# A change to a kernel

A Trainium2 kernel in raw Bass. Each change is traced through the code before it is run; then its result is given, and at the end why.

## The inputs

From the reference program:

~~~python
D_MODEL = 1024
BATCH = 1
SEQ = 256
DEPTH = 2
N_A_LAYERS = DEPTH // 2
N_B_LAYERS = DEPTH - N_A_LAYERS
RMS_EPS = 1e-6
RET_HEADS = D_MODEL // 256
RET_QK_DIM = D_MODEL // RET_HEADS
RET_V_DIM = 2 * D_MODEL // RET_HEADS
RET_IN_WIDTH = 6 * D_MODEL
RET_CHUNK = 128
RET_ROT_BASE = 10000.0
GN_EPS = 1e-6
ATT_HEADS = 16
ATT_HEAD_DIM = D_MODEL // ATT_HEADS
DIL_GROUPS = ((128, 1), (512, 4), (2048, 16))
N_GROUPS = 3
ATT_BLOCK = 128
ROPE_THETA = 500000.0
ROPE_DIMS = ATT_HEAD_DIM // 4
Q_WIDTH = N_GROUPS * ATT_HEADS * ATT_HEAD_DIM
D_FF = 2816
CONV_WIDTH = 3
MEM_LEN = 256
EPS = 1e-6
GLA_HEADS = 4
GLA_DV = 96
GLA_DK = 48
GLA_QK = GLA_HEADS * GLA_DK
GLA_WIDTH = GLA_HEADS * GLA_DV
GLA_GATE_RANK = 16
GLA_TAU = 16.0
GLA_CHUNK = 64
CONV_WIDTH_2 = 256
CONV_K = 3
MLA_HEADS = 6
MLA_NOPE = 64
MLA_ROPE = 32
MLA_V = 64
MLA_Q_RANK = 256
MLA_KV_RANK = 256
MLA_WIDTH = MLA_HEADS * MLA_V
ROPE_BASE = 10000.0
Q_BLOCK = 128
D_MIX = GLA_WIDTH + CONV_WIDTH_2 + MLA_WIDTH
def setup_inputs(seed=0):
    out = dict(first_inputs(seed))
    for name, value in second_inputs(seed + 1).items():
        if name != "x":
            out[name + "_2"] = value
    return out
def setup_inputs(seed=0):
    import zlib
    import numpy as np
    out = dict(_drawn_inputs(seed))
    spreads = {}
    factors = {'kv_norm': 3.264,
     'norm_ffn_post': 2.89,
     'ffn_conv_b': 2.833,
     'norm_mix_2': 4.492,
     'gla_b_gate_2': 44.078,
     'gla_norm_2': 64.0,
     'mla_q_norm_2': 8.0,
     'mla_kv_norm_2': 8.0,
     'norm_xattn_2': 29.041,
     'norm_mem_2': 27.652,
     'norm_final_2': 7.945}
    for name, (base, spread) in spreads.items():
        noise = np.random.default_rng([zlib.crc32(name.encode()), seed]).standard_normal(out[name].shape)
        drawn = base * np.exp(spread * noise) if base else spread * noise
        out[name] = __import__('jax').numpy.asarray(drawn.astype(out[name].dtype))
    for name, factor in factors.items():
        out[name] = (out[name] * factor).astype(out[name].dtype)
    return out
~~~

## The kernel

This version passes the check below. Parts that the changes do not touch are left out, as marked.

~~~python
from contextlib import ExitStack
import numpy as np
import concourse.bass as bass
from concourse import mybir
ALU = mybir.AluOpType
ACT = mybir.ActivationFunctionType
F32 = mybir.dt.float32
F32R = mybir.dt.float32r
I32 = mybir.dt.int32
AX_X = mybir.AxisListType.X
P = 128
SEQ = 256
NT = SEQ // P
D = 1024
KD = D // P
DEPTH = 2
RET_HEADS, RET_QK, RET_V = 4, 256, 512
RET_KT = RET_HEADS * RET_V // P
ATT_HEADS, ATT_HD, GROUPS = 16, 64, ((128, 1), (512, 4), (2048, 16))
# ... lines 20 to 30 stand in the diff
FF_TILES = D_FF // P
UPS = FF_TILES // 2
ROPE_AT, MEM_AT = 4, UPS - 3
MEM_LEN = 256
GLA_H, GLA_DK, GLA_DV, GLA_C, GLA_RANK, GLA_TAU = 4, 48, 96, 64, 16, 16.0
# ... lines 36 to 40 left out
MQK = NOPE + MROPE
# ... lines 42 to 49 left out
NEG = -1.0e30
SPLITS = (GQK, GQK, GV, GLA_RANK, GV, CONV, CONV, CONV, CONV, RANK, RANK, MROPE, MLA_W)
CUT = np.cumsum((0,) + SPLITS)
# ... lines 53 to 57 left out
def weight_blocks():
    r = np.arange
    blocks = []
# ... lines 61 to 65 left out
    def ffn(layer):
        for i in range(FF_TILES):
            cols = np.concatenate([r(P) + i * P + half * D_FF for half in range(2)])
            blocks.append(("block", "ffn_w_up", layer, cols, r(KD)))
            if i % 2 and i > 1:
                blocks.append(("out", "ffn_w_down", layer, r(D), r(2) + i - 3))
        blocks.append(("out", "ffn_w_down", layer, r(D), r(2) + 2 * (UPS - 1)))
# ... lines 73 to 81 stand in the diff
    part = lambda *ps: np.concatenate([r(CUT[p], CUT[p + 1]) for p in ps])
    pairs = lambda p, q: np.concatenate([r(P) + CUT[s] + u * P for u in range(2) for s in (p, q)])
    mem = r(MEM_H * MEM_HD)
    for l in range(DEPTH):
        blocks.append(("block", "mem_wk_2", l, mem, r(KD)))
        for cols in (part(9, 10), part(0, 1, 3), part(2)):
            blocks.append(("block", "w_in_2", l, cols, r(KD)))
# ... lines 89 to 92 left out
        for cols in (part(11, 12), part(4), pairs(5, 7), pairs(6, 8)):
# ... lines 94 to 101 left out
    chunks, starts, at = [], [], 0
    for kind, name, layer, cols, ks in weight_blocks():
# ... lines 104 to 109 left out
COLS = {}
# ... lines 111 to 115 left out
    COLS[_name] = _at
    _at += _n
NCOLS = _at
def shape_tables():
# ... lines 120 to 122 left out
    ident = np.eye(P, dtype=f)
    log_gamma = np.log(f(1.0) - f(2.0) ** (f(-5.0) - np.arange(RET_HEADS, dtype=f))).astype(f)
    diff = (np.arange(SEQ)[None, :] - tok[:, None]).astype(f)
    decay = [np.where(diff >= 0, np.exp(np.maximum(diff, 0) * g), 0).astype(f) * f(RET_QK ** -0.5) for g in log_gamma]
    inv = (f(1.0) / (f(10000.0) ** np.linspace(0.0, 1.0, RET_QK // 2, dtype=f))).astype(f)
# ... lines 128 to 141 stand in the diff
        t = np.concatenate([t, t], axis=1).astype(f)[place].reshape(NT, P, 1, ROPE_DIMS)
        return np.broadcast_to(t, (NT, P, ITEMS, ROPE_DIMS)).transpose(1, 0, 2, 3).reshape(P, -1)
    dil = np.concatenate(masks + [by_token(np.cos(ang)), by_token(np.sin(ang))], axis=1)
    causal = [np.where((tok[:, None] + qt * P) >= np.arange((qt + 1) * P)[None, :], f(0), f(NEG)).astype(f) for qt in range(NT)]
    same = (tok[:, None] // GLA_C) == (tok[None, :] // GLA_C)
    upto = (same & (tok[:, None] <= tok[None, :])).astype(f)
    after = (same & (tok[:, None] > tok[None, :])).astype(f)
# ... lines 149 to 151 left out
def hybrid_stack(nc, x_in, wstream, cols_d, rows_in, gate_in, mem_in, pos_in, ident_d, ret_in, dil_in, sec_in, out):
    chunks, starts, _ = chunk_plan()
# ... lines 154 to 156 left out
    with ctx:
        def sb(name, shape, dt=F32):
            return ctx.enter_context(nc.sbuf_tensor(name, shape, dt))
        def sem(name):
            return ctx.enter_context(nc.semaphore(name))
# ... lines 162 to 167 left out
        ahi, alo = ahl[:, :, 0, :], ahl[:, :, 1, :]
        bhi = sb("bhi", [P, 2 * KD, SEQ], F32R)
        blo = sb("blo", [P, 2 * KD, SEQ], F32R)
        ident = sb("ident", [P, P])
        cols = sb("cols", [P, NCOLS])
# ... lines 173 to 190 left out
        x_sq, x_rstd, ph_rstd = stat[:, 78:80], stat[:, 80:82], stat[:, 82:84]
# ... lines 192 to 196 left out
        pair = ctx.enter_context(nc.psum_tensor("pair", [P, 2, 2, 512], F32))
        bank = ctx.enter_context(nc.psum_tensor("bank", [P, 4, 512], F32))
# ... lines 199 to 224 left out
        d_v = [cut(1536 + i * 768, NT, PW) for i in range(2)]
        d_t = cut(3072, ITEMS, SEQ)
        d_p = [cut(4608 + i * NT * DIL_W, NT * DIL_W) for i in range(2)]
        d_pt = [cut(6912 + i * NT * DIL_W, NT * DIL_W) for i in range(2)]
# ... lines 229 to 231 left out
        d_mask = tables[:, 0:NT * DIL_W]
# ... lines 233 to 257 left out
        upto, after = tables[:, 384:512], tables[:, 512:640]
# ... lines 259 to 280 left out
        drained_a = [sem(f"drained_by_act{i}") for i in range(2)]
# ... lines 282 to 290 left out
        dve_step, act_step = sem("dve_step"), sem("act_step")
# ... lines 292 to 299 left out
        max_ready, exp_done, p_turned = sem("max_ready"), sem("exp_done"), sem("p_turned")
        pt_act, pt_dve = sem("pt_by_act"), sem("pt_by_dve")
# ... lines 302 to 311 left out
        q_hi, q_lo = sem("q_hi"), sem("q_lo")
        o_split = sem("o_split")
# ... lines 314 to 324 left out
            def at(self, what):
                return self.n.get(what, 0)
            def next_block(self, reader):
                p = self.block % 2
                before = dict(self.by[p])
                self.block += 1
                self.by[p][reader] += 1
                return p, self.by[p][reader], before
        def part_count(c, at):
            return sum(len(ps) - 1 for ps in FIRST_PARTS[:c]) + FIRST_PARTS[c].index(at) + 1
# ... lines 335 to 338 left out
        post_scratch = cut(10000, NT, D)
        LAST = ATT_HEADS - 1
# ... lines 341 to 346 stand in the diff
            return 0 if h == MEM_H - 1 else 3
        def mix_base(l):
            return RET_HEADS + (l + 1) * MLA_H + l * MEM_H
        block = ctx.enter_context(nc.Block())
        @block.sync
        def _(sp):
            sp.dma_start(ident[:, :], ident_d).then_inc(ident_in, 16)
# ... lines 354 to 356 left out
            for c, cuts in enumerate(FIRST_PARTS):
                src = wstream[starts[c]:starts[c] + P * width[c]].rearrange("(p n) -> p n", p=P)
                for a, b in zip(cuts, cuts[1:]):
                    sp.dma_start(raw[:, c, a:b], src[:, a:b]).then_inc(w_landed[c] if b == CW else part_in[n], 16)
                    n += 1
            def load(c, ahead=0, offset=0):
                if c >= RAW:
                    sp.wait_ge(lo_ready, ahead + (c - RAW + 1))
                src = wstream[bass.ds(offset + starts[c], P * width[c])].rearrange("(p n) -> p n", p=P)
                sp.dma_start(raw[:, c % RAW, 0:width[c]], src).then_inc(w_landed[c % RAW], 16)
            for c in range(len(FIRST_PARTS), RAW):
                load(c)
            sp.dma_start(cols[:, DEPTH * KD:], cols_d[:, DEPTH * KD:]).then_inc(cols_in_sem, 16)
# ... lines 370 to 390 left out
        def _(pool):
# ... lines 392 to 465 left out
            for l in range(DEPTH):
# ... lines 467 to 473 left out
                for f in range(2):
                    pool.tensor_scalar(c_o[:, f, :], c_u[:, f, :], cols[:, cw + f * 3 + 2:cw + f * 3 + 3], None, ALU.mult).then_inc(conv_pool, 1)
# ... lines 476 to 497 left out
        def _(pe):
            w = Walk()
            def product(out_ap, lhi, llo, rhi, rlo, first, last):
                pe.matmul(out_ap, lhi, rhi, start=first, stop=False, skip_group_check=True)
                pe.matmul(out_ap, lhi, rlo, start=False, stop=False, skip_group_check=True)
                return pe.matmul(out_ap, llo, rhi, start=False, stop=last, skip_group_check=True)
            def begin_block(reader):
                p, _, before = w.next_block(reader)
                if before["a"]:
                    pe.wait_ge(drained_a[p], before["a"])
                if before["v"]:
                    pe.wait_ge(drained_v[p], before["v"])
# ... lines 510 to 518 stand in the diff
                    c = w.chunk
                    pe.wait_ge(lo_ready, c + 1)
                    slot = c % RING
                    for step, s in (("high", 0), ("high", 1), ("low", 0), ("high", 2), ("low", 1), ("high", 3), ("low", 2), ("low", 3)):
                        k = 4 * half + s
                        (high_row if step == "high" else low_row)(k)
                        sl = slice(s * wd, (s + 1) * wd)
                        for t in range(NT):
                            o = pair[:, p, t, 0:wd]
                            if step == "high":
                                pe.matmul(o, tile(bhi[:, k, :], t), whi[:, slot, sl], start=k == 0, stop=False, skip_group_check=True)
                                pe.matmul(o, tile(bhi[:, k, :], t), wlo[:, slot, sl], start=False, stop=False, skip_group_check=True)
                            else:
                                mm = pe.matmul(o, tile(blo[:, k, :], t), whi[:, slot, sl], start=False, stop=k == KD - 1, skip_group_check=True)
                        if step == "high" and k == 1:
                            last_turned()
                    mm.then_inc(chunk_used, 1)
                    w.chunk += 1
            def tokens(reader, hi, lo, k0=0, lhs_ready=None, between=(), tile=in_order):
                p = begin_block(reader)
                name, layer, cs, ks = chunks[w.chunk]
                wd = len(cs)
                left = (KD if len(ks) == 4 else len(ks))
                k = 0
                between = list(between)
                while k < left:
                    c = w.chunk
                    pe.wait_ge(lo_ready, c + 1)
                    slot = c % RING
                    for s in range(len(ks)):
                        if lhs_ready is not None and s % 2 == 0:
                            lhs_ready(k, k + 2)
                        sl = slice(s * wd, (s + 1) * wd)
                        for t in range(NT):
                            mm = product(pair[:, p, t, 0:wd], tile(hi[:, k0 + k, :], t), tile(lo[:, k0 + k, :], t),
                                         whi[:, slot, sl], wlo[:, slot, sl], k == 0, k == left - 1)
                        k += 1
                        if s == len(ks) - 1:
                            mm.then_inc(chunk_used, 1)
                        if s % 2 and between:
                            between.pop(0)()
                    w.chunk += 1
            def features(reader, hi, lo, k0=0, lhs_ready=None, between=()):
                p = begin_block(reader)
                between = list(between)
# ... lines 564 to 597 left out
            def up_tile(held=None, between=(), merged=True):
                p = begin_block("v")
                between = list(between)
# ... lines 601 to 668 left out
            def summed_in_pairs(second_free=None):
                into, sums_read[:] = [], []
                for t in range(NT):
                    if t and second_free is not None:
                        p, _, earlier = w.next_block("v")
# ... lines 674 to 757 left out
            def spread_rows():
                pe.wait_ge(x_rstd_ready, w.up("x_rstd", NT))
                for t in range(NT):
                    mm = pe.matmul(bank[:, 0, t * P:(t + 1) * P], x_rstd[:, t:t + 1].to_broadcast([P, P]), ident[:, :], start=True, stop=True)
                mm.then_inc(rstd_spread, 1)
                w.up("spread")
# ... lines 764 to 774 stand in the diff
            for _ in range(WARM_UP):
                pe.matmul(bank[:, 0, 0:P], xn[:, 0, 0:P], xn[:, 0, 0:P], start=True, stop=True)
# ... lines 777 to 790 left out
            def ret_mix(h):
                pe.wait_ge(masked, 2 * (h + 1))
                pe.wait_ge(drained_a[r_vpair[h][0]], r_vpair[h][1])
# ... lines 794 to 826 left out
            def ffn(l):
                held = []
# ... lines 829 to 844 left out
            def dil_turn(b):
                pe.wait_ge(roped, 4 * (b + 1))
                if b:
                    pe.wait_ge(pt_act, 2 * b)
                    pe.wait_ge(pt_dve, 2 * b)
                for r in range(3):
                    for i in range(2):
                        src, tile = (d_k, 2 * r + i) if 2 * r + i < 3 else (d_q, 2 * r + i - 3)
                        for t in range(NT):
# ... lines 854 to 861 stand in the diff
                if h == 0:
                    pe.wait_ge(qk_out, 3 * (b + 1))
                elif n < LAST:
                    pe.wait_ge(pt_act, n)
                    pe.wait_ge(pt_dve, n)
# ... lines 867 to 879 stand in the diff
                pe.wait_ge(p_weighed, 2 * (n + 1))
                for s in range(0, NT * DIL_W, P):
                    mm = pe.transpose(dil_banks(n)[:, s:s + P], d_p[n % 2][:, s:s + P], ident[:, :])
                mm.then_inc(p_turned, 1)
            def dil_mix(b):
                pe.wait_ge(pt_act, 2 * (b + 1))
                pe.wait_ge(pt_dve, 2 * (b + 1))
                pe.wait_ge(drained_a[d_vpair[b][0]], d_vpair[b][1])
# ... lines 888 to 901 stand in the diff
            pe.wait_ge(post_ready, 2 + 4)
            held = []
            turn_rows(added, (0, 2, 0), aside, held)
            d_vpair = {}
            for b in range(PAIRS):
# ... lines 907 to 914 left out
                    at[9] = lambda c=c: dil_scores(c, 1)
                if b >= 2:
                    at[0] = lambda c=b - 2: dil_pturn(c, 1)
# ... lines 918 to 932 stand in the diff
            steps = [lambda: dil_pturn(c - 1, 1), lambda: (dil_mix(c - 1), dil_turn(c)), lambda: (dil_scores(c, 0), dil_scores(c, 1)),
                     nothing]
            for i in range(2):
                pe.wait_ge(o_split, 2 * (i + 1))
                to_model(bhi, blo, (KD + 2 * i, KD + 2 * i + 1), i == 0, False, into, steps[2 * i:2 * i + 2],
# ... lines 938 to 946 left out
            pe.wait_ge(o_split, 6)
# ... lines 948 to 954 left out
            pe.wait_ge(o_split, 7)
# ... lines 956 to 960 left out
            pe.wait_ge(o_split, 8)
# ... lines 962 to 972 left out
            for l in range(DEPTH):
# ... lines 974 to 1006 left out
                def gla_sums():
# ... lines 1008 to 1011 left out
                    for h in range(GLA_H):
                        for i, c in enumerate((1, 2)):
                            rows = slice((c % 2) * GLA_C, (c % 2 + 1) * GLA_C)
# ... lines 1015 to 1235 left out
        def _(act):
# ... lines 1237 to 1241 left out
            def first_hi(c, i):
# ... lines 1243 to 1246 left out
                if b == CW:
                    act.wait_ge(part_hi, part_count(c, a))
                    act.activation(warm, half[:, 0:1], ACT.Copy).then_inc(hi_ready, 1)
            def split_hi(c):
                while split[0] <= min(c + RING, NCH - 1):
# ... lines 1252 to 1255 left out
                    act.activation(whi[:, n % RING, 0:width[n]], raw[:, n % RAW, 0:width[n]], ACT.Copy).then_inc(hi_ready, 1)
# ... lines 1257 to 1275 left out
            def post_squares(in_pairs=False):
# ... lines 1277 to 1279 left out
                for t, sums in enumerate((first, last)):
                    for nb in range(2):
                        if t and nb:
                            act.wait_ge(chunk_used, w.chunk)
                        else:
# ... lines 1285 to 1303 stand in the diff
                if scale is None:
                    ins = act.activation(dst, pair[:, p, :, 0:wd], func)
                else:
                    for t in range(NT):
                        ins = act.activation(dst[:, t, :], pair[:, p, t, 0:wd], func, scale=scale[:, t:t + 1])
                ins.then_inc(drained_a[p], 1)
            def spread_row(squared=False):
                act.wait_ge(rstd_spread, w.up("spread"))
                if squared:
                    act.activation(rstd_sq, bank[:, 0, 0:SEQ], ACT.Square).then_inc(act_step, 1)
                act.activation(rstd_row[:, :], bank[:, 0, 0:SEQ], ACT.Copy).then_inc(spread_out, 1)
            def x_scale_ready():
                act.wait_ge(x_rstd_ready, w.up("x_rstd", NT))
# ... lines 1317 to 1331 left out
            def ret_out(h):
                k0 = 4 * h
# ... lines 1334 to 1362 left out
            def mem_out(l, half):
                p, n, _ = w.next_block("v")
# ... lines 1365 to 1378 left out
            def ffn(l):
# ... lines 1380 to 1386 left out
                for i in range(FF_TILES):
                    j = i // 2
                    passed()
                    p, n, _ = w.next_block("v")
# ... lines 1391 to 1396 left out
                    elif i < FF_TILES - 1:
                        at = fc + i * 4
                        act.wait_ge(gate_scaled, w.up("gate"))
                        act.activation(f_conv[i % 2], f_gate[i % 2], ACT.Identity,
                                       bias=cols[:, at + 3:at + 4], scale=cols[:, at + 2:at + 3]).then_inc(conv_base, 1)
# ... lines 1402 to 1427 left out
                        mem_out(0, 1)
                        catch_up()
# ... lines 1430 to 1441 stand in the diff
            row_squares(added)
            def qk_copy(b):
                for r in range(3):
                    act.wait_ge(qk_turned, 3 * b + r + 1)
                    act.activation(d_t[:, 2 * r:2 * r + 2, :], bank[:, r, :], ACT.Copy).then_inc(qk_out, 1)
            def dil_exp(b, h):
# ... lines 1448 to 1450 left out
                for qt, sl in enumerate((slice(0, DIL_W), slice(DIL_W, 2 * DIL_W))):
                    act.activation(d_p[n % 2][:, sl], d_p[n % 2][:, sl], ACT.Exp, bias=shift[:, qt:qt + 1],
                                   scale=ATT_HD ** -0.5, accum_out=total[:, qt:qt + 1]).then_inc(exp_done, 1)
            def dil_pt(b, h):
# ... lines 1455 to 1460 stand in the diff
                    dil_pt(b - 2, 1)
                used(1)
# ... lines 1463 to 1465 left out
                if b == 0:
                    used(1)
                    act.wait_ge(rstd_spread, w.up("spread"))
                    act.activation(ph_rstd, bank[:, 0, 0:NT], ACT.Copy).then_inc(spread_out, 1)
                    act.wait_ge(spread_out, w.at("spread"))
                read_block(d_k, PW, scale=ph_rstd)
                if b:
                    dil_exp(c, 0)
# ... lines 1474 to 1480 stand in the diff
                if b:
                    dil_exp(c, 1)
                passed()
                read_block(d_q, PW, scale=ph_rstd)
# ... lines 1485 to 1499 left out
            def summed(t):
                if t == 1:
                    w.chunk += 1
                p, n, _ = w.next_block("v")
                act.wait_ge(drained_v[p], n)
            for l in range(DEPTH):
# ... lines 1506 to 1511 left out
                p, n, _ = w.next_block("a")
                act.activation(e_kT.rearrange("p (a b) m -> p a (b m)", a=2), pair[:, p, :, :], ACT.Copy).then_inc(drained_a[p], 1)
# ... lines 1514 to 1519 left out
                p, n, _ = w.next_block("v")
# ... lines 1521 to 1552 left out
                p, n, _ = w.next_block("a")
# ... lines 1554 to 1577 left out
                p, n, _ = w.next_block("a")
# ... lines 1579 to 1638 left out
                p, n, _ = w.next_block("v")
# ... lines 1640 to 1653 left out
                p, n, _ = w.next_block("a")
                act.activation(e_v[:, :, 0:2 * MEM_HD], pair[:, p, :, 0:2 * MEM_HD], ACT.Copy).then_inc(drained_a[p], 1)
                catch_up()
                p, n, _ = w.next_block("a")
# ... lines 1658 to 1690 left out
                p, n, _ = w.next_block("a")
# ... lines 1692 to 1706 left out
            act.activation(post_scratch[:, 0, :], x[:, 0, :], ACT.Square, scale=D ** -0.5, accum_out=x_sq[:, 0:1]).then_inc(x_ssq, 1)
            act.wait_ge(x_half, 4 * 3 + 2 * DEPTH)
            act.activation(post_scratch[:, 1, 0:D // 2], x[:, 1, 0:D // 2], ACT.Square, scale=D ** -0.5, accum_out=sq_sum[:, 0:1]).then_inc(x_ssq, 1)
            summed(1)
            act.activation(post_scratch[:, 1, D // 2:D], x[:, 1, D // 2:D], ACT.Square, scale=D ** -0.5, accum_out=sq_sum[:, 1:2]).then_inc(x_ssq, 1)
            act.wait_ge(gained, 1)
            act.wait_ge(x_rstd_ready, w.up("x_rstd", NT))
            act.activation(xn[:, 1, 0:D // 2], xn[:, 1, 0:D // 2], ACT.Copy, scale=x_rstd[:, 1:2]).then_inc(scaled, 1)
# ... lines 1715 to 1717 left out
        def _(dve):
            w = Walk()
            split = [len(FIRST_PARTS)]
            def split_lo(c):
                while split[0] <= min(c + RING, NCH - 1):
                    n = split[0]
                    dve.wait_ge(hi_ready, n + 1)
                    dve.tensor_tensor(wlo[:, n % RING, 0:width[n]], raw[:, n % RAW, 0:width[n]],
                                      whi[:, n % RING, 0:width[n]].bitcast(F32), ALU.subtract).then_inc(lo_ready, 1)
# ... lines 1727 to 1735 left out
            def catch_up():
                split_lo(w.chunk - 1)
# ... lines 1738 to 1759 stand in the diff
                gains = gain_row[:, :].rearrange("p (n c) -> p n c", n=2)
                xg = xn[:, :, :].rearrange("p t (n c) -> p t n c", n=2)
                sums, done = [], []
                for t in range(NT):
                    if in_pairs:
                        p, n, _ = w.next_block("v")
                        sums.append(pair[:, p, :, :])
                        done.append((drained_v[p], n))
# ... lines 1768 to 1778 left out
                dve.wait_ge(gain_in, 16 * w.up("gain"))
# ... lines 1780 to 1795 left out
            def add_product():
                xh = x[:, :, :].rearrange("p t (n c) -> p t n c", n=2)
                p, n, _ = w.next_block("v")
                dve.wait_ge(half_summed, w.up("half", 2))
                dve.tensor_tensor(xh[:, 0, :, :], xh[:, 0, :, :], pair[:, p, :, :], ALU.add).then_inc(drained_v[p], 1)
                p, n, _ = w.next_block("v")
# ... lines 1802 to 1809 left out
            def mem_out(l, half):
                p, n, _ = w.next_block("v")
# ... lines 1812 to 1844 left out
            def rotate(h):
                p, n, _ = w.next_block("v")
# ... lines 1847 to 1886 left out
            for h in range(RET_HEADS):
# ... lines 1888 to 1904 left out
                p, n, _ = w.next_block("a")
# ... lines 1906 to 1937 left out
            def ffn(l):
# ... lines 1939 to 1944 left out
                for i in range(FF_TILES):
                    passed()
                    p, n, _ = w.next_block("v")
# ... lines 1948 to 1967 left out
                    dve.scalar_tensor_tensor(cv[:, 2:SEQ], gate[:, 0:SEQ - 2], cols[:, at:at + 1], cv[:, 2:SEQ], ALU.mult, ALU.add).then_inc(conv_done, 1)
# ... lines 1969 to 1986 left out
                    elif i % 2 and i > 1:
                        used(1)
# ... lines 1989 to 2000 stand in the diff
                dve.tensor_tensor(d_rc, v[:, :, 0:ROPE_DIMS], dcos, ALU.mult).then_inc(dve_step, 1)
                dve.tensor_tensor(d_rs, v[:, :, 0:ROPE_DIMS], dsin, ALU.mult).then_inc(dve_step, 1)
                dve.wait_ge(dve_step, w.up("step", 2))
                h = ROPE_DIMS // 2
                dve.tensor_tensor(v[:, :, 0:h], d_rc[:, :, 0:h], d_rs[:, :, h:2 * h], ALU.subtract).then_inc(roped, 1)
                dve.tensor_tensor(v[:, :, h:2 * h], d_rc[:, :, h:2 * h], d_rs[:, :, 0:h], ALU.add).then_inc(roped, 1)
            top, top_neg = mx, nmx
            def softmax_max(src, mask, dst, parts, scale, n, prior, own=None):
                mx, nmx = own or (top, top_neg)
                dve.wait_ge(scored, RET_HEADS + n + 1)
                if n and own is None:
                    dve.wait_ge(exp_done, 2 * n)
                if prior:
                    dve.wait_ge(p_turned, prior)
                for more, qt, s, m in parts:
                    if more and qt == 0:
                        dve.wait_ge(dve_step, w.at("step"))
                    dve.tensor_tensor_reduce(dst[:, m], src[:, s], mask[:, m], 1.0, mx[:, qt:qt + 1] if more else -3.0e38,
                                             ALU.add, ALU.max, mx[:, qt:qt + 1]).then_inc(dve_step, 1)
                    w.up("step")
                dve.wait_ge(dve_step, w.at("step"))
# ... lines 2022 to 2029 stand in the diff
                dve.wait_ge(p_turned, n + 1)
                if n >= 2:
                    dve.wait_ge(pair_mixed, b)
                dve.tensor_copy(d_pt[n % 2][:, DIL_W:2 * DIL_W], dil_banks(n)[:, DIL_W:2 * DIL_W]).then_inc(pt_dve, 1)
            def dil_weigh(b, h):
                n = 2 * b + h
                dve.wait_ge(exp_done, 2 * (n + 1))
                if n:
                    dve.wait_ge(p_weighed, 2 * n)
                step(dve.reciprocal(rden, last_den if n == LAST else den))
                for t in range(NT):
                    sl = slice(t * DIL_W, (t + 1) * DIL_W)
                    dve.tensor_scalar(d_p[n % 2][:, sl], d_p[n % 2][:, sl], rden[:, t:t + 1], None, ALU.mult).then_inc(p_weighed, 1)
# ... lines 2043 to 2053 stand in the diff
                    dil_pt(b - 2, 1)
                used(1)
                used(1)
                p, n, _ = w.next_block("a")
# ... lines 2058 to 2074 left out
                p, n, _ = w.next_block("a")
# ... lines 2076 to 2094 left out
            for l in range(DEPTH):
# ... lines 2096 to 2105 left out
                p, n, _ = w.next_block("v")
# ... lines 2107 to 2141 left out
                p, n, _ = w.next_block("v")
# ... lines 2143 to 2359 left out
def kernel(**inputs):
# ... lines 2361 to 2365 left out
    for (name, layer, cs, ks), at in zip(chunks, starts):
# ... lines 2367 to 2374 left out
    cols = np.concatenate([tile(a["norm_mix_pre"]), tile(a["kv_norm"]), tile(a["norm_ffn_pre"]), tile(a["ret_gn_gain"]),
                           tile(a["norm_mix_2"]), tile(a["norm_xattn_2"]), tile(a["norm_mem_2"]), tile(gla),
                           tile(a["mla_q_norm_2"]), tile(a["mla_kv_norm_2"]), ff, cw], axis=1)
    post, ffp = a["norm_mix_post"], a["norm_ffn_post"]
    rows = np.stack([post[0], ffp[0], post[1], ffp[1], a["norm_final_2"]])
    gate = np.concatenate([a["gla_w_gate_2"], a["gla_b_gate_2"][:, None, :]], axis=1).transpose(1, 0, 2).reshape(GLA_RANK + 1, -1)
    ident, ret, dil, sec = shape_tables()
# ... lines 2382 to 2385 left out
    args = [nc.dram_tensor(k, v.shape, mybir.dt.from_np(v.dtype), kind="ExternalInput").ap() for k, v in arrays.items()]
    args.append(nc.dram_tensor("out_d", (SEQ, D), F32, kind="ExternalOutput").ap())
# ... lines 2388 to 2390 left out
~~~

## The check

Each version is built for the chip and then run in the instruction-level simulator with its race detector on. The run must end, and the outputs must be finite and agree with the reference within bounds. A version can fail by a data race, a semaphore race, a deadlock, NaN or inf, wrong values, a read of memory that it has not written, or a refusal by the build. The simulator fills memory that was never written with NaN and refuses most reads of bytes that still belong to an earlier tile.

## Change 1, to the kernel above

~~~diff
--- before.py
+++ after.py
@@ -20,11 +20,12 @@
 NG = len(GROUPS)
 ROPE_DIMS = ATT_HD // 4
 PAIRS = ATT_HEADS // 2
-ORDER = (0, 2, 1)
 PLACES = ((0, 0), (0, 1), (1, 1), (0, 2), (1, 2), (1, 0))
-assert all(d == 1 or d % NT == 0 for w, d in GROUPS)
-DIL_KEYS = tuple(SEQ if d == 1 else P for w, d in GROUPS)
-DIL_W = sum(DIL_KEYS)
+CLASSES = 2 * NT
+CLS = SEQ // CLASSES
+assert all(d == 1 or d % CLASSES == 0 for w, d in GROUPS)
+DIL_W = SEQ + 2 * CLS
+V_PLACES = tuple((h, g) for g in range(NG) for h in range(2))
 PW = 2 * NG * ATT_HD
 ITEMS = 2 * NG
 D_FF = 2816
@@ -73,9 +74,10 @@
     ffn(0)
     gw = ATT_HEADS * ATT_HD
     for b in range(PAIRS):
-        cols = np.concatenate([r(ATT_HD) + g * gw + (2 * b + h) * ATT_HD for h, g in PLACES])
+        at = lambda places: np.concatenate([r(ATT_HD) + g * gw + (2 * b + h) * ATT_HD for h, g in places])
+        cols = at(PLACES)
         blocks.append(("block", "att_w_kv", None, cols, r(KD)))
-        blocks.append(("block", "att_w_kv", None, cols + NG * gw, r(KD)))
+        blocks.append(("block", "att_w_kv", None, at(V_PLACES) + NG * gw, r(KD)))
         blocks.append(("block", "att_w_q", 0, cols, r(KD)))
     blocks.append(("out", "att_w_o", 0, r(D), r(KD)))
     ffn(1)
@@ -128,14 +130,17 @@
     ang = (n.astype(f)[None, :] * inv[:, None]).astype(f).astype(np.float64)
     cos, sin = np.cos(ang).astype(f), np.sin(ang).astype(f)
     ret = np.concatenate(decay + [cos, cos, sin, sin], axis=1)
-    place = np.concatenate([n[t::NT] for t in range(NT)])
+    classes = [[n[2 * t + c::CLASSES] for c in range(2)] for t in range(NT)]
+    place = np.concatenate([keys for halves in classes for keys in halves])
+    def mask(g, queries, keys):
+        window, dil = GROUPS[g]
+        dist = queries[:, None] - keys[None, :]
+        return np.where((dist >= 0) & (dist % dil == 0) & (dist <= window), f(0), f(NEG)).astype(f)
     masks = []
     for qt in range(NT):
-        for g in ORDER:
-            window, dil = GROUPS[g]
-            keys = place if DIL_KEYS[g] == SEQ else place[qt * P:(qt + 1) * P]
-            dist = place[qt * P:(qt + 1) * P, None] - keys[None, :]
-            masks.append(np.where((dist >= 0) & (dist % dil == 0) & (dist <= window), f(0), f(NEG)).astype(f))
+        masks.append(mask(0, place[qt * P:(qt + 1) * P], place))
+        masks.append(np.concatenate([np.concatenate([mask(g, own, own) for g in ((1, 2), (2, 1))[c]], axis=1)
+                                     for c, own in enumerate(classes[qt])], axis=0))
     inv = (f(500000.0) ** (-np.arange(0, ROPE_DIMS, 2, dtype=f) / f(ROPE_DIMS))).astype(f)
     ang = (n.astype(f)[:, None] * inv[None, :]).astype(f).astype(np.float64)
     def by_token(t):
@@ -341,6 +346,10 @@
         def dil_banks(n):
             b = 2 if n == LAST else 0
             return bank[:, b:b + 2, :].rearrange("p a b -> p (a b)")
+        def in_place(rows):
+            return rows.rearrange("p (r j) -> p r j", r=CLASSES)
+        def by_class(rows):
+            return rows.rearrange("p (j r) -> p r j", r=CLASSES)
         def mixed_bank(b):
             return bank[:, 0 if b == PAIRS - 1 else 3, 0:SEQ]
         def mix_bank(h):
@@ -510,9 +519,7 @@
                 return p
             def in_order(rows, t):
                 return rows[:, t * P:(t + 1) * P]
-            def by_phase(rows, t):
-                return rows.rearrange("p (j t) -> p j t", t=NT)[:, :, t]
-            def first_tokens(reader, last_turned, tile):
+            def first_tokens(reader, last_turned, tile=in_order):
                 p = begin_block(reader)
                 wd = len(chunks[w.chunk][2])
                 for half in range(2):
@@ -764,11 +771,13 @@
             def spread_phases():
                 pe.wait_ge(q_lo, 2)
                 pe.wait_ge(x_rstd_ready, w.up("x_rstd", NT))
-                phase = ident[:, :].rearrange("p (j t) -> p j t", t=NT)
+                of_class = ident[:, :].rearrange("p (j r) -> p j r", r=CLASSES)
                 for t in range(NT):
-                    rows = slice(t * P // NT, (t + 1) * P // NT)
-                    for f in range(NT):
-                        mm = pe.matmul(bank[rows, 0, f:f + 1], phase[:, :, f], x_rstd[:, t:t + 1], start=True, stop=True)
+                    for c in range(2):
+                        for part in range(NT):
+                            rows = slice(c * CLS + part * CLS // NT, c * CLS + (part + 1) * CLS // NT)
+                            mm = pe.matmul(bank[rows, 0, t:t + 1], of_class[:, :, 2 * t + c], x_rstd[:, part:part + 1], start=True, stop=True,
+                                           tile_position=(0, rows.start))
                 mm.then_inc(rstd_spread, 1)
                 w.up("spread")
             pe.wait_ge(seeded, 1)
@@ -854,8 +863,6 @@
                             mm = pe.transpose(bank[:, r, (i * NT + t) * P:(i * NT + t + 1) * P],
                                               src[:, t, tile * P:(tile + 1) * P], ident[:, :])
                     mm.then_inc(qk_turned, 1)
-            def spot(g, qt):
-                return qt * SEQ + (0, 512 + P, 512)[g]
             def dil_scores(b, h):
                 n = 2 * b + h
                 flat = dil_banks(n)
@@ -867,13 +874,18 @@
                 else:
                     pe.wait_ge(o_split, b)
                 for qt in range(NT):
-                    for g in range(NG):
-                        i = PLACES.index((h, g))
-                        rows = slice((i % 2) * ATT_HD, (i % 2 + 1) * ATT_HD)
-                        nk = DIL_KEYS[g]
-                        k0 = 0 if nk == SEQ else qt * P
-                        mm = pe.matmul(flat[:, spot(g, qt):spot(g, qt) + nk], d_t[rows, 3 + i // 2, qt * P:(qt + 1) * P],
-                                       d_t[rows, i // 2, k0:k0 + nk], start=True, stop=True)
+                    i = PLACES.index((h, 0))
+                    rows = slice((i % 2) * ATT_HD, (i % 2 + 1) * ATT_HD)
+                    pe.matmul(flat[:, qt * 512:qt * 512 + SEQ], d_t[rows, 3 + i // 2, qt * P:(qt + 1) * P], d_t[rows, i // 2, :],
+                              start=True, stop=True)
+                    for side in range(2):
+                        for c in range(2):
+                            i = PLACES.index((h, ((1, 2), (2, 1))[c][side]))
+                            rows = slice((i % 2) * ATT_HD, (i % 2 + 1) * ATT_HD)
+                            own = slice(qt * P + c * CLS, qt * P + (c + 1) * CLS)
+                            at = qt * 512 + SEQ + side * CLS
+                            mm = pe.matmul(flat[c * CLS:(c + 1) * CLS, at:at + CLS], d_t[rows, 3 + i // 2, own], d_t[rows, i // 2, own],
+                                           start=True, stop=True)
                 mm.then_inc(scored, 1)
             def dil_pturn(b, h):
                 n = 2 * b + h
@@ -888,14 +900,19 @@
                 if b and b < PAIRS - 1:
                     pe.wait_ge(o_split, b)
                 v = d_v[b % 2]
-                todo = [(0, kt, kt, range(NT)) for kt in range(NT)] + [(g, NT + a, qt, (qt,)) for a, g in enumerate(ORDER[1:]) for qt in range(NT)]
-                for a, (g, at, kt, qts) in enumerate(todo):
+                out_t = [mixed_bank(b)[h * ATT_HD:(h + 1) * ATT_HD, :] for h in range(2)]
+                pt = [d_pt[h].rearrange("p (q c) -> p q c", q=NT) for h in range(2)]
+                for kt in range(NT):
                     for h in range(2):
-                        i = PLACES.index((h, g))
-                        pt = d_pt[h].rearrange("p (q c) -> p q c", q=NT)[:, qts[0]:qts[-1] + 1, at * P:(at + 1) * P]
-                        out_t = mixed_bank(b)[h * ATT_HD:(h + 1) * ATT_HD, qts[0] * P:(qts[-1] + 1) * P].rearrange("p (q c) -> p q c", c=P)
-                        mm = pe.matmul(out_t, v[:, kt, i * ATT_HD:(i + 1) * ATT_HD], pt, start=a == 0, stop=a == len(todo) - 1,
-                                       skip_group_check=True)
+                        pe.matmul(out_t[h].rearrange("p (q c) -> p q c", q=NT), v[:, kt, h * ATT_HD:(h + 1) * ATT_HD],
+                                  pt[h][:, :, kt * P:(kt + 1) * P], start=kt == 0, stop=False, skip_group_check=True)
+                for qt in range(NT):
+                    for c in range(2):
+                        for h in range(2):
+                            item = slice(P + c * P + h * ATT_HD, P + c * P + (h + 1) * ATT_HD)
+                            own = slice(qt * P + c * CLS, qt * P + (c + 1) * CLS)
+                            mm = pe.matmul(out_t[h][:, own], v[:, qt, item], pt[h][:, qt, SEQ + c * CLS:SEQ + (c + 1) * CLS], start=False,
+                                           stop=(qt, c) == (NT - 1, 1), skip_group_check=True)
                 mm.then_inc(pair_mixed, 1)
             aside = next_pair()
             keep_warm(aside, 18)
@@ -918,15 +935,15 @@
                     at[2] = lambda c=b - 2: (dil_mix(c), dil_turn(c + 1))
                 steps = [at[i] for i in range(12)]
                 if b == 0:
-                    first_tokens("a", held[0], by_phase)
+                    first_tokens("a", held[0])
                 else:
-                    tokens("a", bhi, blo, between=steps[0:4], tile=by_phase)
-                tokens("a", bhi, blo, between=steps[4:8], tile=by_phase)
+                    tokens("a", bhi, blo, between=steps[0:4])
+                tokens("a", bhi, blo, between=steps[4:8])
                 p = (w.block - 1) % 2
                 d_vpair[b] = (p, w.by[p]["a"])
                 if b == 0:
                     pe.wait_ge(q_lo, KD)
-                tokens("a", ahi, alo, between=steps[8:12], tile=by_phase)
+                tokens("a", ahi, alo, between=steps[8:12])
             c = PAIRS - 1
             second_free = []
             into = summed_in_pairs(second_free)
@@ -1285,19 +1302,21 @@
                             act.wait_ge(half_summed, w.up("half"))
                         i = 2 * t + nb
                         act.activation(scratch[:, t, nb, :], sums[:, nb, :], ACT.Square, accum_out=sq_sum[:, i:i + 1]).then_inc(ssq_ready, 1)
-            def turn_out(dst, tiles, gain, src=None, each=False):
+            def turn_out(dst, tiles, gain, src=None, each=False, classes=False):
                 g = w.up("turn") - 1
                 act.wait_ge(turned, g + 1)
                 for i, k in enumerate(tiles):
                     for hi, gcol in zip(dst, gain):
-                        mm = act.activation(hi[0][:, hi[1] + k, :], src[:, i * SEQ:(i + 1) * SEQ], ACT.Copy,
-                                            scale=1.0 if gcol is None else cols[:, gcol + k:gcol + k + 1])
+                        o, rows = hi[0][:, hi[1] + k, :], src[:, i * SEQ:(i + 1) * SEQ]
+                        if classes:
+                            o, rows = in_place(o), by_class(rows)
+                        mm = act.activation(o, rows, ACT.Copy, scale=1.0 if gcol is None else cols[:, gcol + k:gcol + k + 1])
                     if each and i == 0:
                         mm.then_inc(row_hi, 1)
                 mm.then_inc(turned_hi, 1)
-            def rows_out(dst, gain, each=False):
+            def rows_out(dst, gain, each=False, classes=False):
                 for g in range(KD // 2):
-                    turn_out(dst, (2 * g, 2 * g + 1), gain, bank[:, g, :], each)
+                    turn_out(dst, (2 * g, 2 * g + 1), gain, bank[:, g, :], each, classes)
             def read_block(dst, cs=None, func=ACT.Copy, scale=None):
                 p, n, _ = w.next_block("a")
                 wd = 512 if cs is None else cs
@@ -1430,12 +1449,12 @@
                 post_squares()
             ffn(0)
             w.up("x_rstd", NT)
-            rows_out([(bhi, 0)], [COLS["kv_norm"]], True)
+            rows_out([(bhi, 0)], [COLS["kv_norm"]], True, True)
             catch_up()
             for k in range(KD):
                 if k % 2 == 0:
                     act.wait_ge(turned_lo, w.at("turn") - KD // 2 + k // 2 + 1)
-                ins = act.activation(ahi[:, k, :], bank[:, k // 2, (k % 2) * SEQ:(k % 2 + 1) * SEQ], ACT.Copy,
+                ins = act.activation(in_place(ahi[:, k, :]), by_class(bank[:, k // 2, (k % 2) * SEQ:(k % 2 + 1) * SEQ]), ACT.Copy,
                                scale=cols[:, COLS["norm_mix_pre"] + KD + k:COLS["norm_mix_pre"] + KD + k + 1])
                 if k % 2:
                     ins.then_inc(q_hi, 1)
@@ -1455,6 +1474,17 @@
                 n = 2 * b + h
                 act.wait_ge(p_turned, n + 1)
                 act.activation(d_pt[n % 2][:, 0:DIL_W], dil_banks(n)[:, 0:DIL_W], ACT.Copy).then_inc(pt_act, 1)
+            def read_values(v):
+                p, n, _ = w.next_block("a")
+                low, high = slice(0, CLS), slice(CLS, P)
+                for t in range(NT):
+                    act.activation(v[low, t, 0:2 * P], pair[low, p, t, 0:2 * P], ACT.Copy, scale=ph_rstd[low, t:t + 1]).then_inc(act_step, 1)
+                    act.activation(v[high, t, :].rearrange("p (a d) -> p a d", a=3)[:, 0:3:2, :],
+                                   pair[high, p, t, 0:2 * P].rearrange("p (a d) -> p a d", a=2), ACT.Copy,
+                                   scale=ph_rstd[high, t:t + 1]).then_inc(act_step, 1)
+                    act.activation(v[high, t, P:2 * P], pair[low, p, t, 2 * P:3 * P], ACT.Copy, scale=ph_rstd[low, t:t + 1]).then_inc(act_step, 1)
+                    ins = act.activation(v[low, t, 2 * P:3 * P], pair[high, p, t, 2 * P:3 * P], ACT.Copy, scale=ph_rstd[high, t:t + 1])
+                    ins.then_inc(drained_a[p] if t == NT - 1 else act_step, 1)
             for b in range(PAIRS):
                 c = b - 1
                 if b >= 2:
@@ -1474,7 +1504,7 @@
                 used(2 if b else 1)
                 if b >= 2:
                     act.wait_ge(pair_mixed, b - 1)
-                read_block(d_v[b % 2], PW, scale=ph_rstd)
+                read_values(d_v[b % 2])
                 if b:
                     dil_pt(c, 0)
                 used(1)
@@ -1738,22 +1768,24 @@
             def step(ins):
                 ins.then_inc(dve_step, 1)
                 dve.wait_ge(dve_step, w.up("step"))
-            def low_half(lo, src, hi, gcol):
+            def low_half(lo, src, hi, gcol, classes=False):
+                if classes:
+                    lo, src, hi = in_place(lo), by_class(src), in_place(hi)
                 if gcol is None:
                     return dve.tensor_tensor(lo, src, hi.bitcast(F32), ALU.subtract)
                 return dve.scalar_tensor_tensor(lo, src, cols[:, gcol:gcol + 1], hi.bitcast(F32), ALU.mult, ALU.subtract)
-            def turn_out(dst, tiles, gain, src, each=False):
+            def turn_out(dst, tiles, gain, src, each=False, classes=False):
                 dve.wait_ge(turned_hi, w.up("turn"))
                 for i, k in enumerate(tiles):
                     for (hi, lo, k0), gcol in zip(dst, gain):
                         ins = low_half(lo[:, k0 + k, :], src[:, i * SEQ:(i + 1) * SEQ], hi[:, k0 + k, :],
-                                       None if gcol is None else gcol + k)
+                                       None if gcol is None else gcol + k, classes)
                     if each and i == 0:
                         ins.then_inc(row_lo, 1)
                 ins.then_inc(turned_lo, 1)
-            def rows_out(dst, gain, each=False):
+            def rows_out(dst, gain, each=False, classes=False):
                 for g in range(KD // 2):
-                    turn_out(dst, (2 * g, 2 * g + 1), gain, bank[:, g, :], each)
+                    turn_out(dst, (2 * g, 2 * g + 1), gain, bank[:, g, :], each, classes)
             def add_post(in_pairs=False):
                 w.chunk += 1
                 w.up("half", 3)
@@ -1989,12 +2021,12 @@
                 add_post()
             ffn(0)
             w.up("spread")
-            rows_out([(bhi, blo, 0)], [COLS["kv_norm"]], True)
+            rows_out([(bhi, blo, 0)], [COLS["kv_norm"]], True, True)
             catch_up()
             for k in range(KD):
                 dve.wait_ge(q_hi, k // 2 + 1)
                 low_half(alo[:, k, :], bank[:, k // 2, (k % 2) * SEQ:(k % 2 + 1) * SEQ], ahi[:, k, :],
-                         COLS["norm_mix_pre"] + KD + k).then_inc(q_lo, 1)
+                         COLS["norm_mix_pre"] + KD + k, True).then_inc(q_lo, 1)
             def rope(buf, p, n):
                 v = buf.rearrange("p t (i d) -> p (t i) d", d=ATT_HD)
                 dve.wait_ge(drained_a[p], n)
@@ -2022,8 +2054,7 @@
                 dve.tensor_scalar(nmx, mx, -scale, None, ALU.mult).then_inc(max_ready, 1)
             def dil_max(b, h):
                 n = 2 * b + h
-                softmax_max(dil_banks(n), d_mask, d_p[n % 2], ((False, 0, slice(0, SEQ), slice(0, SEQ)), (False, 1, slice(SEQ, 512), slice(512, 512 + SEQ)),
-                             (True, 0, slice(512, 512 + SEQ), slice(SEQ, 512)), (True, 1, slice(512 + SEQ, 1024), slice(512 + SEQ, 1024))),
+                softmax_max(dil_banks(n), d_mask, d_p[n % 2], ((False, 0, slice(0, DIL_W), slice(0, DIL_W)), (False, 1, slice(512, 512 + DIL_W), slice(DIL_W, 2 * DIL_W))),
                             ATT_HD ** -0.5, n, n - 1 if n >= 2 else 0, (last_mx, last_nmx) if n == LAST else None)
             def dil_pt(b, h):
                 n = 2 * b + h
@@ -2043,11 +2074,10 @@
             dve.wait_ge(tables_in, 16)
             def dil_osplit(b):
                 dve.wait_ge(pair_mixed, b + 1)
-                place = lambda rows: rows.rearrange("p (j t) -> p t j", t=NT)
-                src = mixed_bank(b).rearrange("p (t j) -> p t j", t=NT)
-                dve.tensor_copy(place(bhi[:, KD + b, :]), src).then_inc(dve_step, 1)
+                src = in_place(mixed_bank(b))
+                dve.tensor_copy(by_class(bhi[:, KD + b, :]), src).then_inc(dve_step, 1)
                 dve.wait_ge(dve_step, w.up("step"))
-                dve.tensor_tensor(place(blo[:, KD + b, :]), src, place(bhi[:, KD + b, :].bitcast(F32)), ALU.subtract).then_inc(o_split, 1)
+                dve.tensor_tensor(by_class(blo[:, KD + b, :]), src, by_class(bhi[:, KD + b, :].bitcast(F32)), ALU.subtract).then_inc(o_split, 1)
             for b in range(PAIRS):
                 c = b - 1
                 if b >= 2:
~~~

### Trace

1. Hunks in order.
- Constants: `ORDER` and `DIL_KEYS` go; `CLASSES` = 4, `CLS` = 64, `DIL_W` = 384 (was 256+128+128 = 512), and `V_PLACES` is new.
- `weight_blocks`: value columns are ordered by `V_PLACES`.
- `shape_tables`: `place` by four classes, new masks.
- Helpers `in_place` and `by_class`; `by_phase` is removed.
- PE `spread_phases`: eight 32-row matmuls into bank 0, with `tile_position`.
- PE `dil_scores`: new places in `dil_banks(n)`. `dil_mix`: class products. `tokens` calls use the default tile.
- ACT and DVE `turn_out`/`rows_out`, `ahi`/`alo`: permuted writes.
- ACT `read_values`: block into `d_v`, `act_step` increments.
- DVE `dil_max` slices and `dil_osplit` views.

2. Table and token order. `place` runs through `n[0::4]`, `n[1::4]`, `n[2::4]`, `n[3::4]`. `in_place(o)[r, j]` is column 64r+j and `by_class(rows)[r, j]` is token 4j+r, so the write puts token 4j+r at 64r+j. Row c*64+j of tile t is class 2t+c, as in `classes`. Dilations 4 and 16 need distances divisible by 4, so only keys of the same class count. Each mask row set is 256 + 64 + 64 = 384 wide, 768 for both tiles, matching `tables[:, 0:NT * DIL_W]`. This agrees.

3. Is `spread_phases` consistent with that? Part 0 gives tokens 4j+r for j 0..31 at rows c*64+0..31, part 1 gives j 32..63 at c*64+32..63. Starts are 0, 32, 64 and 96, and `tile_position=(0, rows.start)` matches the output partition. Stationary is 128 x 32, moving 128 x 1. `start=True` clears bits in one quadrant, not data, so column 0 survives column 1. Closed.

4. Values. A block holds g0 in columns 0:128, g1 in 128:256, g2 in 256:384. `read_values` puts g0 and low g1 straight into the low rows. High rows get g0 in 0:128 and g1 in 256:384 through `[:, 0:3:2, :]`. High rows 128:256 get low g2, and low rows 256:384 get high g2. `dil_mix` for c=0 reads item columns 128:256: low rows g1, high rows g2, of class 0. The transposed weights have side 0 = g1 and side 1 = g2 for c=0. For c=1 the order is (2,1), and columns 256:384 hold g2 low, g1 high. All 128 x 384 cells are written per t. The values match.

5. Do the added `act_step` increments upset a count? The printed increment in `spread_row` carries no `w.up` either, but any waiters on `act_step` would stand in left-out lines. This place cannot be decided.

6. `dil_mix` accumulation. For each h, kt=0 has `start=True` over 256 columns of its own 64 partitions; kt=1 and the four class products have `start=False` with bits set. h=0 and h=1 lie in different quadrants. K is 128 everywhere, so there is no row-tile mix. Closed.

7. `dil_scores` with numbers. Old: `spot` gave g0 at 0 and 256 (bank 0 of the two), g1 and g2 at 512..1023 (bank 1). For h=0, g0 has i=0 (rows 0:64), g1 has i=1 and g2 has i=3 (rows 64:128). Each bank was thus written from one row tile. For h=1: g0 i=5 rows 64:128; g1 i=2 and g2 i=4 rows 0:64; again one row tile per bank. New, h=0, qt=0: the g0 matmul writes columns 0:256 of bank 0 with K rows 0:64; the next writes columns 256:320 of the same bank, partitions 0:64, with K rows 64:128. For qt=1 the same happens at 512 and 768, both in bank 1. Is anything between them? The first of them has no increment and no wait stands between. The Trainium skill's PSUM page says that different row tiles may not access one bank at the same time and that software must synchronise them; such writes of one tiling mode into one bank x quadrant raise PSUM_COLLISION. In-order completion does not close this, since tiles of different row groups overlap in one tiling mode. An exposed conflict on every head, if the two share a tiling mode.

8. Softmax source. `dil_max` reads 0:384 and 512:896, the written columns, and writes 0:384 and 384:768 of `d_p`. Then `dil_pturn` does `for s in range(0, NT * DIL_W, P)`: s = 0, 128, 256, 384, 512, 640. The first four results fill bank 0 of `dil_banks(n)`, the last two are in bank 1.

9. Who drains those? ACT: `act.wait_ge(p_turned, n + 1)`, then a copy of `dil_banks(n)[:, 0:DIL_W]`, columns 0:384, all in bank 0. DVE: `dve.wait_ge(p_turned, n + 1)`, then `dil_banks(n)[:, DIL_W:2 * DIL_W]`, columns 384:768. Columns 384:511 lie in bank 0. With `DIL_W` 512 ACT had exactly bank 0 and DVE exactly bank 1; now both read bank 0 over all 128 partitions.

10. Does a wait order the two reads? For n=0 both waits are met by the one `p_turned` increment; DVE's further `pair_mixed` wait is for n >= 2 and names an earlier pair. `pt_act` and `pt_dve` are waited on by PE only in the printed lines; nothing makes DVE wait for this head's ACT copy. In a middle trip, n=6, DVE waits `pair_mixed` 3 and ACT `p_turned` 7, still unordered. At n=15 `dil_banks` moves to banks 2 and 3 with the same straddle.

11. Does a read against a read count? The skill's PSUM page says ScalarE read with VectorE read on one bank x quadrant raises the collision, even at disjoint columns. The code itself guards such pairs: ACT waits `turned_lo` before reading `bank[:, k // 2]` for `ahi`, and DVE waits `q_hi` per bank.

12. Remaining: `d_p` ends at 4608+1536 = 6144 and `d_pt` at 6912+1536 = 8448, inside the old extents. `dil_osplit` inverts the order properly: `in_place` source into `by_class` destination.

13. Weighing: the mathematics and layouts agree. The unordered ACT and DVE reads of one bank after the same `p_turned` occur for every head; the mixed row tiles in `dil_scores` come earlier in each head. The unordered reads are a bank conflict, so the forecast is a race report on PSUM.

Verdict before the run: it fails with a data race (chance of passing: 12 in 100).

### Result

The version failed with a data race.

~~~text
PsumBankConflict: PSUM bank conflict (core 0): DVE READ(bank) and the earlier Activation READ(bank) both use PSUM bank 4, partitions 0-31, and nothing orders them: the earlier instruction is Activation instruction #280 and engine DVE is only synchronized with Activation instructions through #271.
Prior Instruction I-9312 : ACT Activation wait:S[p_turned]>=1 out=[dt.float32@arena_set+6912:[[13344, 128], [1, 384]]] in=[dt.float32@bank_set:[[2048, 128], [1, 384]], 0, 1, 0] func=ActivationFunctionType.Copy  update:S[pt_by_act]++1
Current Instruction I-11336 : DVE TensorCopy wait:S[p_turned]>=1 out=[dt.float32@arena_set+7296:[[13344, 128], [1, 384]]] in=[dt.float32@bank_set+384:[[2048, 128], [1, 384]]]  update:S[pt_by_dve]++1
~~~

## Trying a fix

Steps 8 to 10 found it: I-9312 reads columns 0:384, I-11336 reads 384:768 (offset 384), both after p_turned 1, overlapping in bank 4. Each tile's transposes need their own bank. Step 7's mixed row tiles also share banks; PLACES can give each head one row half.

~~~diff
--- before.py
+++ after.py
@@ -21,5 +21,5 @@
 ROPE_DIMS = ATT_HD // 4
 PAIRS = ATT_HEADS // 2
-PLACES = ((0, 0), (0, 1), (1, 1), (0, 2), (1, 2), (1, 0))
+PLACES = ((0, 0), (1, 0), (0, 1), (1, 1), (0, 2), (1, 2))
 CLASSES = 2 * NT
 CLS = SEQ // CLASSES
@@ -892,5 +892,6 @@
                 pe.wait_ge(p_weighed, 2 * (n + 1))
                 for s in range(0, NT * DIL_W, P):
-                    mm = pe.transpose(dil_banks(n)[:, s:s + P], d_p[n % 2][:, s:s + P], ident[:, :])
+                    o = s + s // DIL_W * (512 - DIL_W)
+                    mm = pe.transpose(dil_banks(n)[:, o:o + P], d_p[n % 2][:, s:s + P], ident[:, :])
                 mm.then_inc(p_turned, 1)
             def dil_mix(b):
@@ -2062,5 +2063,5 @@
                 if n >= 2:
                     dve.wait_ge(pair_mixed, b)
-                dve.tensor_copy(d_pt[n % 2][:, DIL_W:2 * DIL_W], dil_banks(n)[:, DIL_W:2 * DIL_W]).then_inc(pt_dve, 1)
+                dve.tensor_copy(d_pt[n % 2][:, DIL_W:2 * DIL_W], dil_banks(n)[:, 512:512 + DIL_W]).then_inc(pt_dve, 1)
             def dil_weigh(b, h):
                 n = 2 * b + h
~~~

ACT now reads 0:384 in the first bank and DVE 512:896 in the second; all six transposes are written there and `d_pt` keeps its layout. With the new `PLACES`, head 0 uses rows 0:64 and head 1 rows 64:128 throughout; weights and scores both follow it. No count or buffer size changes. The remaining risks are a left-out use of `PLACES` and the extra `act_step` increments, whose waiters, if any, are not printed. Chance of passing: 83 in 100.

The patched version passed the check.

The run confirms that separate banks, with no added wait, end the reported conflict, and that the new `PLACES` still gives right values; no chip ran the patched version. The transpose and copy hunks cure the fault and give up no overlap and no part of the change. The `PLACES` hunk was not tested alone, so its need is not proven by the pass. No left-out use of `PLACES` and no `act_step` waiter upset the check.

## Why change 1 failed

The rule that decides the case is the message's and also stands on the Trainium skill's PSUM page: two engines on one bank and quadrant collide, reads against reads and disjoint columns included. In the earlier kernel a `DIL_W` of 512 was also the bank's width in fp32, so ACT's copy and DVE's copy fell in different banks. A chip would be harmed when the copies overlap in time in that bank: the run completes with status 1004, and colliding reads can return wrong data.

The trace in hindsight. Steps 8 to 11 decided it: the straddle, the shared `p_turned` release and the read-against-read rule hold, the first head included. Step 7's row tiles were not what the checker reported, although the first head's `dil_scores` had run before the two reads. Software must synchronise row tiles of one tiling mode sharing a bank and quadrant, and the patched version removes the mix by giving each head one row half. The pass closes step 5's doubt about `act_step`, which rested on left-out lines, as far as the simulator goes, and supports the layouts of steps 2, 4 and 12.

To carry over. When a change shrinks a width that also served as a PSUM bank boundary, recompute which bank each engine's slice falls in, and check that no two engines access one bank and quadrant, reads included, without a wait that orders them; a semaphore that releases both does not.
